# A change to a kernel

A Trainium2 kernel in raw Bass. Each change is traced through the code before it is run; then its result is given, and at the end why.

## The inputs

From the reference program:

~~~python
D_MODEL = 1024
BATCH = 1
SEQ = 512
DEPTH = 1
D_MIX = D_MODEL
ATT_HEADS = 8
ATT_KV_HEADS = 2
ATT_HEAD_DIM = 64
ATT_GROUP = ATT_HEADS // ATT_KV_HEADS
WINDOW = 128
ATT_BLOCK = WINDOW
ROPE_THETA = 10000.0
MLSTM_HEADS = 4
MLSTM_V_DIM = D_MIX // 2 // MLSTM_HEADS
MLSTM_QK_DIM = MLSTM_V_DIM // 2
MLSTM_CHUNK = 64
CONV_WIDTH = 4
F_BIAS_LO = 3.0
F_BIAS_HI = 6.0
PEER_HEADS = 8
PEER_KEYS = 128
PEER_EXPERTS = PEER_KEYS * PEER_KEYS
PEER_QUERY_DIM = 256
PEER_HALF = PEER_QUERY_DIM // 2
PEER_TOPK = 16
PEER_BLOCK = 64
N_MOD = 6
NORM_EPS = 1e-6
ATT_WIDTH = ATT_HEADS * ATT_HEAD_DIM
ATT_KV_WIDTH = ATT_KV_HEADS * ATT_HEAD_DIM
MLSTM_QK_WIDTH = MLSTM_HEADS * MLSTM_QK_DIM
MLSTM_WIDTH = MLSTM_HEADS * MLSTM_V_DIM
IN_SIZES = (ATT_WIDTH, ATT_KV_WIDTH, ATT_KV_WIDTH, MLSTM_QK_WIDTH, MLSTM_QK_WIDTH, MLSTM_WIDTH, MLSTM_HEADS, MLSTM_HEADS, MLSTM_WIDTH)
IN_SPLITS = tuple(int(s) for s in np.cumsum(IN_SIZES)[:-1])
D_IN = int(sum(IN_SIZES))
~~~

The reference program's inputs, by name, type and shape:

~~~text
x: float32 [1, 512, 1024]
c: float32 [1, 1024]
positions: int32 [1, 512]
w_mod: float32 [1, 1024, 6144]
b_mod: float32 [1, 6144]
g_pre_mix: float32 [1, 1024]
g_post_mix: float32 [1, 1024]
w_in: float32 [1, 1024, 2312]
conv_w: float32 [1, 4, 512]
b_igate: float32 [1, 4]
b_fgate: float32 [1, 4]
mlstm_norm_g: float32 [1, 4, 128]
att_sinks: float32 [1, 8]
w_out: float32 [1, 1024, 1024]
g_pre_ffn: float32 [1, 1024]
g_post_ffn: float32 [1, 1024]
peer_wq: float32 [1, 1024, 2048]
peer_keys1: float32 [1, 8, 128, 128]
peer_keys2: float32 [1, 8, 128, 128]
peer_u: float32 [1, 16384, 1024]
peer_v: float32 [1, 16384, 1024]
~~~

## The kernel

This version passes the check below. Parts that the changes do not touch are left out, as marked.

~~~python
from contextlib import ExitStack
import concourse.bass as bass
from concourse import mybir
F32 = mybir.dt.float32
F32R = mybir.dt.float32r
I32 = mybir.dt.int32
U32 = mybir.dt.uint32
ALU = mybir.AluOpType
ACT = mybir.ActivationFunctionType
AX = mybir.AxisListType.X
P = 128
T = 512
NT = T // P
D = 1024
DC = D // P
HEADS, KV, DH = 8, 2, 64
GROUP = HEADS // KV
MH, MV, MQ = 4, 128, 64
TAPS = 4
# ... lines 20 to 25 stand in the diff
C_AQ, C_AK, C_MQ, C_MV, C_MI, C_MF, C_MO, C_END = 0, 512, 768, 1280, 1792, 1796, 1800, 2312
SHIFT1, SCALE1, GATE1, SHIFT2, SCALE2, GATE2 = range(6)
PH, PK, PTOP = 8, 128, 16
NE = PK * PK
NBLK = NE // P
CAND = [(a, b) for a in range(PTOP) for b in range(PTOP) if (a + 1) * (b + 1) <= PTOP]
NCAND = len(CAND)
K = PH * PTOP
NA, NB = P, 64
T0 = NA + NB
TD = T - T0
KB = K * NB // P
GT = 4
GSTEPS = TD // GT
TB = 20
NTB = TD // TB
BG = 8
# ... lines 43 to 70 left out
        for it, n in spread(STEPS_OF[t], range(SEL_AT[t] + 1, ends[t] + 1)).items():
# ... lines 72 to 83 left out
class Chain:
    def __init__(self, eng, sem):
        self.eng, self.sem, self.n = eng, sem, 0
    def put(self, ins):
        self.n += 1
        ins.then_inc(self.sem, 1)
    def wait(self):
        self.eng.wait_ge(self.sem, self.n)
# ... lines 92 to 94 left out
class Banks:
# ... lines 96 to 101 left out
    def wait_free(self, pe, *name):
        k = self.number[name]
        if k >= self.n:
            pe.wait_ge(self.free[k % self.n], k // self.n)
    def wait_full(self, eng, *name):
        k = self.number[name]
        eng.wait_ge(self.full[k % self.n], k // self.n + 1)
    def wait_released(self, eng, *name):
        k = self.number[name]
        eng.wait_ge(self.free[k % self.n], k // self.n + 1)
    def done(self, ins, *name):
        ins.then_inc(self.full[self.number[name] % self.n], 1)
    def release(self, ins, *name):
        ins.then_inc(self.free[self.number[name] % self.n], 1)
def rsqrt(nc, step, y, a, half_a, t):
    step(nc.vector.tensor_scalar(t.bitcast(U32), a.bitcast(U32), 1, None, ALU.logical_shift_right))
# ... lines 118 to 125 stand in the diff
    with ExitStack() as ctx:
        def sb(name, shape, dt=F32):
            return ctx.enter_context(nc.sbuf_tensor(name, shape, dt))
        def sem(name):
            return ctx.enter_context(nc.semaphore(name))
        mods = [("mod", s, h) for h in range(2) for s in (SCALE1, SHIFT1)]
        mods += [("mod", s, h) for s in (GATE1, SCALE2, SHIFT2, GATE2) for h in range(2)]
        mod_no = {m: i for i, m in enumerate(mods)}
        EARLY, BESIDE = 3, 10
        slabs = mods[0:2] + [("in", C_MQ)] + mods[2:EARLY] + [("in", C_AQ), ("in", C_AK), ("in", C_MV), ("in", C_MO)]
        slabs += mods[BESIDE:] + [("out", h) for h in range(2)]
        NW = 3
        slab_no = {s: i for i, s in enumerate(slabs)}
# ... lines 139 to 144 left out
        order = [("rows",)] + [("xT", c) for c in range(DC)]
        order += [("modc", SCALE1, 0), ("modc", SHIFT1, 0)]
        order += [("mq", j) for j in range(4)] + [("modc", SCALE1, 1), ("modc", SHIFT1, 1)]
        order += [(k, t) for k in ("aq", "kv") for t in range(NT)]
        order += modg(GATE1) + [("gi",), ("gf",)] + [("mv", t) for t in range(NT)] + [("modc", SCALE2, h) for h in range(2)]
        order += [("qT", t) for t in range(NT)] + [("kT",), ("gcol",)] + [("rb", h) for h in range(MH)]
        order += scores(0) + mscore(0) + [("modc", SHIFT2, h) for h in range(2)] + [("mo", 0)] + scores(1) + [("mo", 1)]
        order += probsT(0) + av_of(0) + mvalue(0) + mscore(1) + [("mo", 2)]
        order += scores(2) + probsT(1) + av_of(1) + mvalue(1) + mscore(2) + [("mo", 3)]
        order += scores(3) + probsT(2) + av_of(2) + mvalue(2) + mscore(3) + modg(GATE2)
        order += probsT(3) + av_of(3) + mvalue(3)
# ... lines 156 to 167 stand in the diff
        pos_i = sb("pos_i", [P, NT], I32)
        pos = sb("pos", [P, NT])
        inv_freq = sb("inv_freq", [P, DH // 2])
        sinks = sb("sinks", [P, HEADS])
        g_post = sb("g_post", [P, D])
        gg1 = sb("gg1", [P, D])
# ... lines 174 to 210 left out
        den = sb("den", [P, 4])
        bank_full = [sem(f"bank_full{i}") for i in range(8)]
        bank_free = [sem(f"bank_free{i}") for i in range(8)]
        bk = Banks(psum, order, bank_full, bank_free)
        slab_in = [sem(f"slab_in{i}") for i in range(NW)]
# ... lines 216 to 228 stand in the diff
        def att_turned(copy, eng, n, g):
            bk.wait_full(eng, "av", n, g)
            src = bk("av", n, g).rearrange("p (c i q) -> p c i q", i=2, q=P)
            for i in range(2):
                rows_ = slice(i * DH, (i + 1) * DH)
                ins = copy(att_T[rows_, 2 * g:2 * g + 2, n * P:(n + 1) * P], src[rows_, :, i, :])
            bk.release(ins, "av", n, g)
        def x_new(t):
            return late[:, t * D:(t + 1) * D]
        @block.sync
        def _(sp):
            for t in range(NT):
                sp.dma_start(x_sb[:, t, :], A["x"][0, t * P:(t + 1) * P, :]).then_inc(x_in[t], 16)
            sp.dma_start(rows[0:48, :], A["b_mod"][0].rearrange("(r p) -> r p", p=P)).then_inc(S["rows_in"], 16)
            sp.dma_start(rows[48:56, :], A["g_pre_mix"][0].rearrange("(r p) -> r p", p=P)).then_inc(S["rows_in"], 16)
            sp.dma_start(rows[56:64, :], A["g_pre_ffn"][0].rearrange("(r p) -> r p", p=P)).then_inc(S["rows_in"], 16)
            sp.dma_start(rows[64:80, :], A["conv_w"][0].rearrange("j (r p) -> (j r) p", p=P)).then_inc(S["rows_in"], 16)
            sp.dma_start(rows[80:88, :], A["c"][0].rearrange("(r p) -> r p", p=P)).then_inc(S["rows_in"], 16)
            for n, name in enumerate(slabs):
                if n >= NW:
                    old = slabs[n - NW]
                    if old[0] != "mod":
                        bk.wait_full(sp, *last_use[old])
                    else:
                        sp.wait_ge(S["mods_made"], mod_no[old] + 1)
                if name[0] == "mod":
                    src, c0, w = A["w_mod"], name[1] * D + name[2] * 512, 512
                elif name[0] == "in":
                    src, c0 = A["w_in"], name[1]
                    w = {C_MQ: 512, C_AQ: 512, C_AK: 256, C_MV: 520, C_MO: 512}[c0]
                else:
                    src, c0, w = A["w_out"], name[1] * 512, 512
                sp.dma_start(slab_of(name)[:, :, 0:w],
                             src[0, :, c0:c0 + w].rearrange("(c p) n -> p c n", p=P)).then_inc(slab_in[n % NW], 16)
# ... lines 263 to 268 stand in the diff
            pool.dma_start(pos_i[:], A["positions"][0].rearrange("(t p) -> p t", p=P), allow_slow_non_contiguous=True).then_inc(S["small_in"], 16)
            pool.dma_start(bias_if[:, 0:1], A["b_igate"].rearrange("a h -> h a"), allow_slow_non_contiguous=True).then_inc(S["small_in"], 16)
            pool.dma_start(bias_if[:, 1:2], A["b_fgate"].rearrange("a h -> h a"), allow_slow_non_contiguous=True).then_inc(S["small_in"], 16)
            step(nc.gpsimd.memset(ident[:], 0.0))
            nc.gpsimd.affine_select(out=ident[:], in_=ident[:], compare_op=ALU.not_equal, fill=1.0, base=0,
# ... lines 274 to 287 left out
            for name in mods[EARLY:BESIDE]:
                if mod_no[name] > EARLY:
                    pool.wait_ge(S["mods_made"], mod_no[name])
# ... lines 291 to 300 left out
        def _(pe):
            mm, tr = nc.tensor.matmul, nc.tensor.transpose
# ... lines 303 to 311 left out
            def mod_columns(s, h):
                bk.wait_free(pe, "modc", s, h)
                pe.wait_ge(S["mods_made"], mod_no[("mod", s, h)] + 1)
# ... lines 315 to 318 left out
            def mod_rows(s):
                for h in range(2):
                    pe.wait_ge(S["mods_made"], mod_no[("mod", s, h)] + 1)
# ... lines 322 to 329 left out
            for half in range(2):
# ... lines 331 to 333 left out
                pe.wait_ge(S["hT_ready"], 4 * half + 4)
# ... lines 335 to 371 left out
            for t in range(NT):
                pe.wait_ge(S["qrot_done"], t + 1)
# ... lines 374 to 377 left out
            pe.wait_ge(S["krot_done"], NT)
# ... lines 379 to 404 left out
            def att_values(n):
                pe.wait_ge(S["att_normed"], n + 1)
# ... lines 407 to 416 left out
                pe.wait_ge(S["v_done"], NT)
# ... lines 418 to 482 left out
            def h2_T(t):
                pe.wait_ge(S["xn2_ready"], t + 1)
                for i in range(2):
                    bk.wait_free(pe, "h2T", t, i)
                    for k in range(4):
                        c = 4 * i + k
                        last = tr(bk("h2T", t, i)[:, k * P:(k + 1) * P], x_new(t)[:, c * P:(c + 1) * P], ident[:])
                    bk.done(last, "h2T", t, i)
# ... lines 491 to 497 left out
            pe.wait_ge(S["mh_done"], 1)
            for c in range(4, DC):
                mix_T(c)
            for c in range(4, DC):
                bk.wait_released(pe, "mixT", c)
            for t in range(2):
                out_product(t, range(4, DC))
# ... lines 505 to 512 stand in the diff
            step = Chain(act, S["act_chain"])
            for dst, src in ((inv_freq, A["inv_freq"]), (sinks, A["att_sinks"][0]), (gg1, A["b_mod"][0, GATE1 * D:(GATE1 + 1) * D]),
                             (g_post, A["g_post_mix"][0]), (gg2, A["b_mod"][0, GATE2 * D:(GATE2 + 1) * D]),
                             (m_norm, A["mlstm_norm_g"][0].rearrange("h v -> (h v)"))):
                act.dma_start(dst[:], src.partition_broadcast(P)).then_inc(S["bc_in"], 16)
            for c in range(DC):
                bk.wait_full(act, "xT", c)
                ins = func(hT[:, c, :], bk("xT", c), ACT.Copy)
                bk.release(ins, "xT", c)
# ... lines 522 to 532 left out
            func(gate[:, E_, :], gate[:, E_, :], ACT.Exp, scale=-1.0).then_inc(S["f_exp"], 1)
# ... lines 534 to 540 left out
            act.wait_ge(S["mods_made"], BESIDE)
# ... lines 542 to 545 left out
            act.dma_start(g_post[:], A["g_post_ffn"][0].partition_broadcast(P)).then_inc(S["g_post2_in"], 16)
            func(em[:], gcol[:, :, 4:8], ACT.Exp, scale=-1.0).then_inc(S["em_done"], 1)
            def att_exp(n):
                act.wait_ge(S["att_max"], n + 1)
                keys = P if n == 0 else 2 * P
# ... lines 551 to 553 left out
                func(mx[:, n % 2, 4, :], mx[:, n % 2, 2, :], ACT.Exp).then_inc(S["att_exp"], 1)
# ... lines 555 to 566 left out
            def decays(h):
                act.wait_ge(S["diag_done"], h + 1)
                for s in range(NT):
# ... lines 570 to 576 left out
                    ins.then_inc(S["decay_done"], 1)
# ... lines 578 to 597 left out
            func(o_gate[:], o_gate[:], ACT.Sigmoid).then_inc(S["o_gate_done"], 1)
# ... lines 599 to 602 left out
            def mix_squares(t):
                for h in range(2):
                    bk.wait_full(act, "out", h, t)
                    func(sc[:, 0, 0:2, :], bk("out", h, t).rearrange("p (a b) -> p a b", a=2), ACT.Square,
                         accum_out=stat[:, 0, 2 * t + h:2 * t + h + 1]).then_inc(S["mix_sq"], 1)
                    act.wait_ge(S["mix_sq"], 2 * t + h + 1)
            def h2_modulated(t, i):
                bk.wait_full(act, "h2T", t, i)
                for k in range(4):
                    c = 4 * i + k
                    ins = func(hT[:, c, t * P:(t + 1) * P], bk("h2T", t, i)[:, k * P:(k + 1) * P], ACT.Identity,
                               scale=cols[:, SCALE2 * 8 + c:SCALE2 * 8 + c + 1], bias=cols[:, SHIFT2 * 8 + c:SHIFT2 * 8 + c + 1])
                bk.release(ins, "h2T", t, i)
            for t in range(3):
                mix_squares(t)
            for t in range(3):
                for i in range(2):
# ... lines 620 to 625 stand in the diff
            v = nc.vector
            step = Chain(dve, S["dve_chain"])
            def mean_to_rstd(width, n, at=0):
                row = lambda i: stat[:, i, at:at + n]
                step(v.tensor_scalar(row(2), row(0), 1.0 / width, EPS, ALU.mult, ALU.add))
                rsqrt(nc, step, row(1), row(2), row(3), row(4))
            for t in range(NT):
                dve.wait_ge(x_in[t], 16)
                step(v.tensor_tensor_reduce(out=both[:, t, :], in0=x_sb[:, t, :], in1=x_sb[:, t, :], scale=1.0, scalar=0.0,
                                            op0=ALU.mult, op1=ALU.add, accum_out=stat[:, 0, t:t + 1]))
            mean_to_rstd(D, NT)
# ... lines 637 to 639 left out
            ins = v.tensor_copy(cols[:, 0:88], bk("rows")[:, 0:88])
            bk.release(ins, "rows")
            bk.wait_released(dve, "rows")
            def mod_sum_of(k):
                name, dst = mods[k], mod_sum[:, k % 4, :]
# ... lines 645 to 653 left out
                for c in range(1, DC):
# ... lines 655 to 658 left out
                    else:
                        ins.then_inc(S["mods_made"], 1)
# ... lines 661 to 670 left out
            def mod_row(s, dst, g):
                for half in range(2):
                    at = slice(half * 512, half * 512 + 512)
                    bk.wait_full(dve, "modg", s, half)
                    ins = v.tensor_tensor(dst[:, at], bk("modg", s, half), dst[:, at], ALU.add)
                    bk.release(ins, "modg", s, half)
                    bk.wait_released(dve, "modg", s, half)
                    step(v.tensor_tensor(dst[:, at], dst[:, at], g[:, at], ALU.mult))
            for h in range(2):
# ... lines 680 to 684 left out
                for c in range(4 * h, 4 * h + 4):
                    bk.wait_released(dve, "xT", c)
                    v.tensor_scalar(hT[:, c, :], hT[:, c, :], cols[:, 8 * SCALE1 + c:8 * SCALE1 + c + 1],
                                    cols[:, 8 * SHIFT1 + c:8 * SHIFT1 + c + 1], ALU.mult, ALU.add).then_inc(S["hT_ready"], 1)
# ... lines 689 to 729 left out
            for t in range(NT):
                bk.wait_full(dve, "aq", t)
                src = bk("aq", t).rearrange("p (g j d) -> p g j d", g=KV, j=GROUP)
                dst = q_rot[:, t, :].rearrange("p (j g d) -> p g j d", g=KV, j=GROUP)
# ... lines 734 to 743 left out
                for g in range(KV):
                    ins = v.tensor_tensor(dst[:, g, :, :], dst[:, g, :, :], tmp[:, g, :, :], ALU.add)
                    if g == KV - 1:
                        ins.then_inc(S["qrot_done"], 1)
                        dve.wait_ge(S["qrot_done"], t + 1)
# ... lines 749 to 751 left out
            for t in range(NT):
                bk.wait_full(dve, "kv", t)
                src = bk("kv", t)[:, 0:P].rearrange("p (g d) -> p g d", g=KV)
                dst = k_rot[:, t, :].rearrange("p (g d) -> p g d", g=KV)
# ... lines 756 to 758 left out
                v.tensor_copy(v_att[:, t, :, :, :], bk("kv", t)[:, P:2 * P].rearrange("p (g d) -> p g d", g=KV).unsqueeze(2)
                              .broadcast_to([P, KV, 2, DH])).then_inc(S["v_done"], 1)
# ... lines 761 to 763 left out
                v.tensor_tensor(dst, dst, tmp, ALU.add).then_inc(S["krot_done"], 1)
                dve.wait_ge(S["krot_done"], t + 1)
# ... lines 766 to 801 left out
            def att_soft(n):
                keys = P if n == 0 else 2 * P
# ... lines 804 to 820 left out
                v.tensor_tensor(m[:, 2, :], sinks[:], m[:, 0, :], ALU.subtract).then_inc(S["att_max"], 1)
            def att_norm(n):
                keys = P if n == 0 else 2 * P
                m = mx[:, n % 2, :, :]
                dve.wait_ge(S["att_exp"], n + 1)
                step(v.tensor_tensor(m[:, 5, :], m[:, 3, :], m[:, 4, :], ALU.add))
                step(v.reciprocal(m[:, 5, :], m[:, 5, :]))
                v.tensor_tensor(sc[:, n % 2, :, 0:keys], sc[:, n % 2, :, 0:keys],
                                m[:, 5, :].unsqueeze(2).broadcast_to([P, HEADS, keys]), ALU.mult).then_inc(S["att_normed"], 1)
# ... lines 830 to 841 left out
            def mlstm_weights(h):
                if h >= 2:
                    bk.wait_full(dve, "mv2", h - 2, 1)
                for s in range(NT):
                    n = T - s * P
                    bk.wait_full(dve, "ms", h, s)
                    dve.wait_ge(S["decay_done"], NT * h + s + 1)
# ... lines 849 to 886 left out
            dve.wait_ge(S["g_post2_in"], 16)
# ... lines 888 to 899 left out
            dve.wait_ge(S["o_gate_done"], 1)
            v.tensor_tensor(wide, wide, o_gate[:], ALU.mult).then_inc(S["mh_done"], 1)
            for t in range(NT):
                dve.wait_ge(S["mix_sq"], 2 * t + 2)
# ... lines 904 to 917 left out
                v.tensor_scalar(x_new(t), x_sb[:, t, :], stat[:, 1, 12 + t:13 + t], None, ALU.mult).then_inc(S["xn2_ready"], 1)
            bk.wait_full(dve, "h2T", 3, 1)
            for c in range(4, DC):
                ins = v.tensor_scalar(hT[:, c, 3 * P:T], bk("h2T", 3, 1)[:, (c - 4) * P:(c - 3) * P],
                                      cols[:, SCALE2 * 8 + c:SCALE2 * 8 + c + 1], cols[:, SHIFT2 * 8 + c:SHIFT2 * 8 + c + 1],
                                      ALU.mult, ALU.add)
# ... lines 924 to 935 left out
    step.wait()
    for values, indices, src, spare in rows:
        step.put(v.max_index(indices[:, 8:16], values[:, 8:16], spare))
    step.wait()
RECTS = [(0, 1, 0, 8), (1, 1, 0, 4), (2, 2, 0, 2), (4, 4, 0, 1),
# ... lines 941 to 947 stand in the diff
            return ctx.enter_context(nc.sbuf_tensor(name, shape, dt))
# ... lines 949 to 961 stand in the diff
        rest = sb("rest", [P, NT, P])
# ... lines 963 to 980 stand in the diff
                sp.dma_start(keep["ring"][:, n, :], A["peer_u"][0, n * P:(n + 1) * P, :]).then_inc(keep["u_in"][n], 16)
        @block.scalar
        def _(act):
            func = nc.scalar.activation
            for c in range(0, DC, 2):
                func(hH[:, c:c + 2, :], hT[:, c:c + 2, :], ACT.Copy).then_inc(h_hi, 1)
            def high(s):
                act.wait_ge(wq_in[s % 2], 16 * (s // 2 + 1))
# ... lines 989 to 1005 stand in the diff
                if m >= 2:
                    bk.wait_full(act, "s", m - 2)
                bk.release(func(qT[:, m % 2, :], bk("q", m), ACT.Copy), "q", m)
                if m % 2 and m // 2 + 2 < M // 2:
                    high(m // 2 + 2)
        @block.gpsimd
        def _(pool):
            for s in range(M // 2):
                pool.wait_ge(wq_hi, s + 1)
                nc.gpsimd.tensor_tensor(wqL[:, s % 2, :, :], wq[:, s % 2, :, :], wqH[:, s % 2, :, :].bitcast(F32),
                                        ALU.subtract).then_inc(wq_lo, 1)
        @block.vector
# ... lines 1018 to 1023 stand in the diff
            for m in range(M):
                bk.wait_full(dve, "s", m)
                ins = v.tensor_copy(s_all[:, m, :, :], bk("s", m).rearrange("p (t k) -> p t k", t=NT))
                bk.release(ins, "s", m)
                bk.wait_released(dve, "s", m)
                if m < M - LATE:
# ... lines 1030 to 1044 stand in the diff
                bk.wait_free(pe, "q", m)
                at = slice((m % 2) * P, (m % 2) * P + P)
                for c in range(DC):
                    if m == 0:
                        pe.wait_ge(h_lo, c // 2 + 1)
                    for h in (hH, hL):
                        mm(bk("q", m), wqH[:, s % 2, c, at], h[:, c, :], start=(c == 0 and h is hH), stop=False)
                pe.wait_ge(wq_lo, s + 1)
                for c in range(DC):
# ... lines 1054 to 1070 stand in the diff
                              start=True, stop=True)
                bk.done(last, "s", m)
def peer_block(nc, A, keep, s_all, S_dram, G_dram, out):
    x_sb, gg2, ident, hH, hL, h_rows = (keep[n] for n in ("x", "gg2", "ident", "hH", "hL", "h_rows"))
    val, idx, ub = keep["val"], keep["idx"], keep["ring"]
    with ExitStack() as ctx:
        def sb(name, shape, dt=F32):
            return ctx.enter_context(nc.sbuf_tensor(name, shape, dt))
        def sem(name):
            return ctx.enter_context(nc.semaphore(name))
        def sems(name, n):
            return [sem(f"{name}{i}") for i in range(n)]
        M = 2 * PH
        pool_a = s_all[:].rearrange("p m t k -> p (m t k)")
        vb = pool_a[:, 0:4 * D].rearrange("p (q d) -> p q d", q=RING)
        onehot = pool_a[:, 0:NHOT * GT * 2 * P].rearrange("p (b k i n) -> p b k i n", b=NHOT, k=GT, i=2)
        y0 = pool_a[:, 4 * D:6 * D].rearrange("p (i d) -> p i d", i=2)
        hit_of = lambda nh, n: pool_a[:, 4 * D:4 * D + nh * 8 * n].rearrange("p (a k n) -> p a k n", a=nh, k=8)
        work = pool_a[:, 4 * D + 32 * NCAND:4 * D + (32 + PH) * NCAND].rearrange("p (a n) -> p a n", a=PH)
# ... lines 1090 to 1097 stand in the diff
        aHL = sb("a_hi_lo", [P, 2, TD, 2], F32R)
        s_in = sb("s_in", [P, RING, TD])
        spare = s_in[:].rearrange("p q t -> p (q t)")
        both = spare[:, 0:M * NCAND].rearrange("p (x n) -> p x n", x=M)
        cv, ci = both[:, 0:PH, :], both[:, PH:M, :]
        posf, chosen = (spare[:, 2 * PH * NCAND + i * K:2 * PH * NCAND + (i + 1) * K].rearrange("p (h k) -> p h k", h=PH) for i in range(2))
        dots = sb("dots", [P, K + KB])
        coef = sb("coef", [P, K + KB])
        eidx = sb("eidx", [P, K + KB], U32)
        gate_b = sb("gate_b", [P, KB])
        top = sb("top", [P, NT, PH, PTOP])
        pos = sb("top_pos", [P, PH, PTOP], U32)
# ... lines 1110 to 1116 stand in the diff
        stat = sb("y_stat", [P, 5, 8])
        y = ub
        yc, sq = vb[:, 1, :], vb[:, 0, 0:512]
        ps = ctx.enter_context(nc.psum_tensor("peer_psum", [P, 8, 512], F32))
        uT_of = lambda b: ps[:, 2 * b:2 * b + 2, :].rearrange("p a n -> p (a n)")
        y_bank = lambda g, h: ps[:, 2 * g + h, :]
        rows_in, s_stored, g_stored, g_in = sems("rows_in", RG), sems("s_stored", 2), sems("g_stored", 2), sems("g_in", 2)
        u_in, v_in, s_loaded, out_done = keep["u_in"], sems("v_in", RING), sems("s_loaded", RING), sems("out_done", NT)
        (iota_ready, consts, chain, top_ready, gate_exp, sel_ready, selT_full, selT_done, hot_dve, g_full,
         g_staged, eidx_ready, eidx_b_in, hb_in, row_done, dots_gelu, coef_ready) = (sem(n) for n in (
# ... lines 1127 to 1129 left out
        (u_turned, half_turned, u_high, u_less, u_low, u_low_late, ua_high, ua_low, ub_high, ub_low, u_done, s_ready, v_hi, v_lo, v_done,
         a_ready, a_hi, a_lo, yc_done, folded, y_sq, out_ready) = (sem(n) for n in (
             "u_turned", "half_turned", "u_high", "u_less", "u_low", "u_low_late", "ua_high", "ua_low", "ub_high", "ub_low", "u_done", "s_ready",
             "v_hi", "v_lo", "v_done", "a_ready", "a_hi", "a_lo", "yc_done", "folded", "y_sq", "out_ready"))
        def rows_of(j):
            q = j % RG
            return keep["hT"][:].rearrange("p (q a) t -> p q (a t)", q=4)[:, q, :] if q < 4 else more_rows[:, q - 4, :]
# ... lines 1137 to 1140 left out
        def wait_slot(eng, w):
            if w == 0:
                eng.wait_ge(u_done, LEAD)
            elif w < NF - 1:
                eng.wait_ge(v_done, w)
            elif w == NF - 1:
                eng.wait_ge(u_done, NBLK)
            else:
                eng.wait_ge(v_done, w - 1)
        block = ctx.enter_context(nc.Block())
        @block.sync
        def _(sp):
            def load_u(n):
                sp.dma_start(ub[:, n % RING, :], A["peer_u"][0, n * P:(n + 1) * P, :]).then_inc(u_in[n % RING], 16)
            def load_v(w):
                sp.dma_start(vb[:, w % RING, :], A["peer_v"][0, ORDER[w] * P:(ORDER[w] + 1) * P, :]).then_inc(v_in[w % RING], 16)
            def load_g(i):
                sp.dma_start(gbuf[:, i % 2, :, :, :].rearrange("p q b t -> p (q b t)"),
                             G_dram[ORDER[BG * i] // BG].rearrange("p q n -> p (q n)")).then_inc(g_in[i % 2], 16)
            sp.dma_start(keep["h_rows_b"][NB:P, :], keep["h_rows_b"][0:NB, :]).then_inc(hb_in, 16)
            for it in range(LEAD):
                sp.wait_ge(u_turned, it + 1)
                load_u(it + RING)
                for m in STEPS[it]:
                    if m % (TB // GT) == TB // GT - 1:
                        q = m // (TB // GT)
                        sp.wait_ge(g_staged, m + 1)
                        sp.dma_start(G_dram[:, :, q:q + 1, :].rearrange("g p a n -> p g (a n)"),
                                     stage[:, q % 2, :, :].rearrange("p (g i) t -> p g (i t)", g=NBG)).then_inc(g_stored[q % 2], 16)
                if it == G_END + 2:
                    for i in range(2):
                        sp.wait_ge(g_stored[i], 16 * (NTB // 2))
                    load_g(0)
                if it >= LEAD - 2:
                    sp.wait_ge(g_full, GSTEPS)
# ... lines 1176 to 1179 left out
            for i in range(2):
                sp.wait_ge(s_stored[i], 16 * (LEAD // 2))
            for n in range(LEAD, END):
                if n + RING < NBLK:
                    sp.wait_ge(u_turned, n + 1)
                    load_u(n + RING)
                w = n - LEAD - 1
                if 0 <= w and w + RING < NBLK:
                    sp.wait_ge(a_ready, w + 1)
                    if w + RING >= NF:
                        sp.dma_start(s_in[:, w % RING, :], S_dram[ORDER[w + RING]]).then_inc(s_loaded[w % RING], 16)
                    if w % BG == BG - 1 and w // BG + 2 < NBG:
                        load_g(w // BG + 2)
                    sp.wait_ge(v_lo, w + 1)
                    load_v(w + RING)
            for i, t in enumerate(TILES):
                sp.wait_ge(out_ready, i + 1)
                sp.dma_start(out[0, t * P:(t + 1) * P, :], y[:, t, :]).then_inc(out_done[t], 16)
            for t in range(NT):
                sp.wait_ge(out_done[t], 16)
        @block.gpsimd
        def _(pool):
            nc.gpsimd.iota(iota_i[:], pattern=[[1, P]], base=0, channel_multiplier=0).then_inc(iota_ready, 1)
            pool.wait_ge(eidx_ready, 1)
            for j in range(NROWS):
                if j == EIDX_B_AT:
                    pool.wait_ge(eidx_ready, 2)
                    pool.dma_start(eidx[NB:P, K:K + KB], chosen_u[0:NB, 0, KB:K]).then_inc(eidx_b_in, 16)
                if j == K:
                    pool.wait_ge(eidx_b_in, 16)
                if j == K + 1:
                    pool.wait_ge(sel_ready, 2)
                    pool.dma_start(gate_b[NB:P, :], top[0:NB, 1, :, :].rearrange("p h k -> p (h k)")[:, KB:K]).then_inc(eidx_b_in, 16)
# ... lines 1213 to 1218 left out
        def _(act):
            func = nc.scalar.activation
            def lead_high(n):
# ... lines 1222 to 1224 left out
                func(H[:, n % 2, :], uT_of(n % 2), ACT.Copy).then_inc(u_high, 1)
            def lead_low(n):
                act.wait_ge(u_less, n + 1)
                func(L[:, n % 2, :], uT_of(n % 2), ACT.Copy).then_inc(u_low, 1)
            def gelu(n, bank):
# ... lines 1230 to 1234 left out
                func(act_out[:, n % 2, :], ps[:, bank, 0:TD], ACT.Gelu).then_inc(s_ready, 1)
            def stage_gates(m):
# ... lines 1237 to 1240 left out
                func(stage[:, q % 2, :, t0:t0 + GT], ps[:, 6 + m % 2, :].rearrange("p (i t) -> p i t", t=GT), ACT.Copy).then_inc(g_staged, 1)
            def value_high(w):
                act.wait_ge(v_in[w % RING], 16 * (w // RING + 1))
                wait_slot(act, w)
                func(H[:, slot_of(w), :], vb[:, w % RING, :], ACT.Copy).then_inc(v_hi, 1)
            func(minus_one[:], ident[:], ACT.Copy, scale=-1.0).then_inc(consts, 1)
# ... lines 1247 to 1262 left out
            for n in range(LEAD, END):
# ... lines 1264 to 1266 left out
                if n < NBLK:
                    act.wait_ge(half_turned, n - LEAD + 1)
                    act.wait_ge(u_done, n)
                    func(H[:, 0, 0:512], ps[:, 6 + n % 2, :], ACT.Copy).then_inc(ua_high, 1)
                if 0 <= w < NBLK and n >= NBLK:
                    value_high(w)
                if 0 <= w < NBLK:
                    act.wait_ge(a_ready, w + 1)
                    if w >= 2:
                        act.wait_ge(v_done, w - 1)
                    func(aHL[:, w % 2, :, 0], a[:, w % 2, :], ACT.Copy).then_inc(a_hi, 1)
                if n < NBLK:
                    act.wait_ge(u_turned, n + 1)
                    func(H[:, 0, 512:D], ps[:, 7 - n % 2, :], ACT.Copy).then_inc(ub_high, 1)
                if 0 <= w < NBLK and n < NBLK:
                    value_high(w)
                for i, last in enumerate((K, K + KB)):
                    if n == TURN_OF[last - 1] + 1:
                        act.wait_ge(row_done, last)
                        func(coef[:, i * K:last], dots[:, i * K:last], ACT.Gelu).then_inc(dots_gelu, 1)
            act.wait_ge(v_done, NBLK)
            act.wait_ge(v_lo, NBLK)
            for h in range(2):
                func(yc[:, h * 512:(h + 1) * 512], y_bank(2, h), ACT.Copy).then_inc(yc_done, 1)
# ... lines 1291 to 1298 left out
        def _(pe):
            mm, tr = nc.tensor.matmul, nc.tensor.transpose
# ... lines 1301 to 1362 left out
            def turn(n, half):
                for c in range(4):
                    last = tr(ps[:, 6 + (n + half) % 2, c * P:(c + 1) * P], ub[:, n % RING, (4 * half + c) * P:(4 * half + c + 1) * P], ident[:])
                last.then_inc((half_turned, u_turned)[half], 1)
            def value(w, part):
# ... lines 1368 to 1376 left out
                else:
# ... lines 1378 to 1389 left out
                    last.then_inc(v_done, 1)
# ... lines 1391 to 1414 left out
            for h in range(2):
                pe.wait_ge(yc_done, h + 1)
                mm(ps[:, 6 + h, :], fold[:, 0:P], y0[:, 1, h * 512:(h + 1) * 512], start=True, stop=False)
                mm(ps[:, 6 + h, :], fold[:, NB:3 * NB], yc[:, h * 512:(h + 1) * 512], start=False, stop=True).then_inc(folded, 1)
        @block.vector
        def _(dve):
# ... lines 1421 to 1432 left out
            def take_row():
# ... lines 1434 to 1436 left out
                if j == K:
                    dve.wait_ge(hb_in, 16)
                for i, last in enumerate((K, K + KB)):
                    if j == K + KB + i * K:
                        dve.wait_ge(dots_gelu, i + 1)
                        if i == 0:
                            g = top[:, 0, :, :].rearrange("p h k -> p (h k)")
                        else:
                            dve.wait_ge(eidx_b_in, 32)
                            g = gate_b[:]
                        v.tensor_tensor(coef[:, i * K:last], coef[:, i * K:last], g, ALU.mult).then_inc(coef_ready, 1)
# ... lines 1448 to 1454 stand in the diff
                i, c = (0 if k < K else 1), coef[:, k:k + 1]
                if k in (0, K):
                    v.tensor_scalar(y0[:, i, :], rows_of(j), c, None, ALU.mult).then_inc(row_done, 1)
                else:
                    dve.wait_ge(row_done, j)
                    v.scalar_tensor_tensor(out=y0[:, i, :], in0=rows_of(j), scalar=c, in1=y0[:, i, :],
# ... lines 1461 to 1471 left out
            def choice_turned(t):
# ... lines 1473 to 1475 left out
                v.tensor_copy(selT[:, :, at], ps[:, 6, 0:3 * P].rearrange("p (i t) -> p i t", i=3)[:, :, c0:c0 + n]).then_inc(selT_done, 1)
# ... lines 1477 to 1518 left out
            for t in range(NT):
# ... lines 1520 to 1546 left out
                if t == 0:
                    v.tensor_copy(eidx[:, 0:K], slots).then_inc(eidx_ready, 1)
# ... lines 1549 to 1572 left out
            for n in range(LEAD, END):
# ... lines 1574 to 1578 left out
                if 0 <= w < NBLK:
# ... lines 1580 to 1586 left out
                    dve.wait_ge(g_in[g], 16 * (w // (2 * BG) + 1))
                    if w >= 2:
                        dve.wait_ge(a_hi, w - 1)
                    v.tensor_tensor(a[:, w % 2, :].rearrange("p (q t) -> p q t", t=TB), src.rearrange("p (q t) -> p q t", t=TB),
                                    gbuf[:, g, :, w % BG, :], ALU.mult).then_inc(a_ready, 1)
                if n < NBLK:
# ... lines 1593 to 1596 left out
                    v.tensor_tensor(L[:, 0, 512:D], ps[:, 7 - n % 2, :], H[:, 0, 512:D].bitcast(F32), ALU.subtract).then_inc(ub_low, 1)
# ... lines 1598 to 1615 left out
            for i, t in enumerate(TILES):
                for h in range(2):
                    dve.wait_ge(y_sq, 2 * i + h + 1)
                    step.put(v.tensor_tensor(y[:, t, h * 512:(h + 1) * 512], y_of(t, h), gg2[:, h * 512:(h + 1) * 512], ALU.mult))
            step(v.tensor_reduce(stat[:, 1, 0:NT], stat[:, 0, :].rearrange("p (t h) -> p t h", t=NT), AX, ALU.add))
            step(v.tensor_scalar(stat[:, 2, 0:NT], stat[:, 1, 0:NT], 1.0 / D, EPS, ALU.mult, ALU.add))
            rsqrt(nc, step, stat[:, 1, 0:NT], stat[:, 2, 0:NT], stat[:, 3, 0:NT], stat[:, 4, 0:NT])
            for i, t in enumerate(TILES):
                v.scalar_tensor_tensor(out=y[:, t, :], in0=y[:, t, :], scalar=stat[:, 1, i:i + 1], in1=x_sb[:, t, :],
                                       op0=ALU.mult, op1=ALU.add).then_inc(out_ready, 1)
def build(nc, A, out):
    with ExitStack() as ctx:
# ... lines 1628 to 1634 stand in the diff
        s_all = sb("s_all", [P, 2 * PH, NT, P])
        keep["ring"] = sb("ring", [P, RING, D])
# ... lines 1637 to 1644 stand in the diff
        peer_block(nc, A, keep, s_all, S_dram, G_dram, out)
_INS = ["x", "c", "positions", "w_mod", "b_mod", "g_pre_mix", "g_post_mix", "w_in", "conv_w", "b_igate", "b_fgate",
        "mlstm_norm_g", "att_sinks", "w_out", "g_pre_ffn", "g_post_ffn", "peer_wq", "peer_keys1", "peer_keys2",
        "peer_u", "peer_v"]
def kernel(**inputs):
# ... lines 1650 to 1653 left out
    arrays, A = {}, {}
    for name in _INS:
        a = np.ascontiguousarray(inputs[name])
        arrays[f"in_{name}"] = a
        A[name] = nc.dram_tensor(f"in_{name}", a.shape, mybir.dt.from_np(a.dtype), kind="ExternalInput").ap()
    inv = np.float32(10000.0) ** (-np.arange(0, DH, 2, dtype=np.float32) / np.float32(DH))
    arrays["in_inv_freq"] = inv.astype(np.float32)
    A["inv_freq"] = nc.dram_tensor("in_inv_freq", inv.shape, F32, kind="ExternalInput").ap()
# ... lines 1662 to 1665 left out
~~~

## The check

Each version is built for the chip and then run in the instruction-level simulator with its race detector on. The run must end, and the outputs must be finite and agree with the reference within bounds. A version can fail by a data race, a semaphore race, a deadlock, NaN or inf, wrong values, a read of memory that it has not written, or a refusal by the build. The simulator fills memory that was never written with NaN and refuses most reads of bytes that still belong to an earlier tile.

## Change 1, to the kernel above

~~~diff
--- before.py
+++ after.py
@@ -20,6 +20,7 @@
 NEG = -1.0e30
 EPS = 1e-6
 PI = 3.141592653589793
+SLAB = 8 * 520
 TWO_PI_HI, TWO_PI_MID = 6.28125, 0.0019350051879882812
 TWO_PI_LO = 2 * PI - TWO_PI_HI - TWO_PI_MID
 ROUND = 12582912.0
@@ -118,8 +119,11 @@
     step(nc.vector.tensor_scalar(y.bitcast(I32), t.bitcast(I32), -1.0, float(0x5F3759DF), ALU.mult, ALU.add))
     step(nc.vector.tensor_scalar(half_a, a, -0.5, None, ALU.mult))
     for _ in range(3):
-        step(nc.vector.tensor_tensor(t, y, y, ALU.mult))
-        step(nc.vector.tensor_tensor(t, t, half_a, ALU.mult))
+        if y.shape[1] == 1:
+            step(nc.vector.scalar_tensor_tensor(out=t, in0=y, scalar=half_a, in1=y, op0=ALU.mult, op1=ALU.mult))
+        else:
+            step(nc.vector.tensor_tensor(t, y, y, ALU.mult))
+            step(nc.vector.tensor_tensor(t, t, half_a, ALU.mult))
         step(nc.vector.scalar_tensor_tensor(out=y, in0=t, scalar=1.5, in1=y, op0=ALU.add, op1=ALU.mult))
 def mix_block(nc, A, keep):
     x_sb, hT, ident, cols, gg2 = keep["x"], keep["hT"], keep["ident"], keep["cols"], keep["gg2"]
@@ -156,12 +160,14 @@
         out_of = lambda t: [("out", h, t) for h in range(2)]
         h2T_of = lambda t: [("h2T", t, i) for i in range(2)]
         order += out_of(0) + out_of(1) + [("mixT", c) for c in range(4, 8)]
-        order += out_of(2) + h2T_of(0) + out_of(3) + h2T_of(1) + h2T_of(2) + h2T_of(3)
+        order += out_of(2) + h2T_of(0) + out_of(3) + h2T_of(1) + h2T_of(2)
+        order += [("keys", i) for i in range(4)] + [("h", i) for i in range(4)] + h2T_of(3)
         last_use = {("in", C_MQ): ("mq", 3), ("in", C_AQ): ("aq", 3), ("in", C_AK): ("kv", 3),
                     ("in", C_MV): ("mv", 3), ("in", C_MO): ("mo", 3)}
         last_use |= {("out", h): ("out", h, 3) for h in range(2)}
         psum = ctx.enter_context(nc.psum_tensor("mix_psum", [P, 8, 512], F32))
-        slab = sb("slab", [P, NW, DC, 520])
+        slab = [keep["lot"][:, i * SLAB:(i + 1) * SLAB].rearrange("p (c n) -> p c n", c=DC) for i in range(2)]
+        slab.append(sb("slab", [P, DC, 520]))
         ones = sb("ones", [P, P])
         mod_sum = sb("mod_sum", [P, 4, 512])
         bias_if = sb("bias_if", [MH, 2])
@@ -216,13 +222,13 @@
         x_in = [sem(f"x_in{i}") for i in range(NT)]
         names = ("rows_in bc_in small_in dve_chain act_chain pool_chain consts xn_ready mods_made beside_in angles trig_done "
                  "hT_ready f_abs f_exp f_ln gates_done diag_done em_done conv_pad conv_done silu_e mqk_ready "
-                 "g_post2_in decay_done qrot_done krot_done v_done att_max att_exp att_normed mh_done o_gate_done mix_sq xn2_ready").split()
+                 "g_post2_in decay_done qrot_done krot_done v_done att_max att_exp att_normed mh_done o_gate_done mix_sq xn2_ready keys_in").split()
         S = {n: sem(n) for n in names}
         block = ctx.enter_context(nc.Block())
         def slab_of(name):
             if name[0] == "mod" and EARLY <= mod_no[name] < BESIDE:
                 return x_sb[:].rearrange("p t (i n) -> p (t i) n", i=2)
-            return slab[:, slab_no[name] % NW, :, :]
+            return slab[slab_no[name] % NW]
         def wait_slab(pe, name):
             n = slab_no[name]
             pe.wait_ge(slab_in[n % NW], 16 * (n // NW + 1))
@@ -263,6 +269,14 @@
             sp.wait_ge(S["decay_done"], MH * NT)
             for t in range(NT):
                 sp.dma_start(x_sb[:, t, :], A["x"][0, t * P:(t + 1) * P, :]).then_inc(x_in[t], 16)
+            sp.wait_ge(S["mods_made"], len(mods))
+            for s in range(2):
+                sp.dma_start(keep["wq"][:, s, :, :], A["peer_wq"][0, :, s * 2 * P:(s + 1) * 2 * P]
+                             .rearrange("(c p) n -> p c n", p=P)).then_inc(keep["wq_in"][s], 16)
+            bk.wait_full(sp, "out", 0, 3)
+            for half, name in enumerate(("peer_keys1", "peer_keys2")):
+                sp.dma_start(keep["keys"].rearrange("p (h two) d -> p h two d", two=2)[:, :, half, :],
+                             A[name][0].rearrange("h k d -> k h d")).then_inc(S["keys_in"], 16)
         @block.gpsimd
         def _(pool):
             step = Chain(pool, S["pool_chain"])
@@ -505,8 +519,22 @@
             out_product(2, range(DC))
             h2_T(0)
             out_product(3, range(DC))
-            for t in range(1, NT):
+            for t in range(1, 3):
                 h2_T(t)
+            pe.wait_ge(S["keys_in"], 32)
+            for i in range(4):
+                bk.wait_free(pe, "keys", i)
+                for k in range(4):
+                    last = tr(bk("keys", i)[:, k * P:(k + 1) * P], keep["keys"][:, 4 * i + k, :], ident[:])
+                bk.done(last, "keys", i)
+            for t, n in ((0, NA), (1, NB)):
+                for i in range(2):
+                    bk.wait_released(pe, "h2T", t, i)
+                    bk.wait_free(pe, "h", 2 * t + i)
+                    for k in range(4):
+                        last = tr(bk("h", 2 * t + i)[0:n, k * P:(k + 1) * P], hT[:, 4 * i + k, t * P:t * P + n], ident[:])
+                    bk.done(last, "h", 2 * t + i)
+            h2_T(3)
         @block.scalar
         def _(act):
             func = nc.scalar.activation
@@ -620,6 +648,13 @@
                     h2_modulated(t, i)
                 if t == 0:
                     mix_squares(3)
+            for i in range(4):
+                bk.wait_full(act, "keys", i)
+                bk.release(func(keep["keysT"][:, 4 * i:4 * i + 4, :], bk("keys", i).rearrange("p (m k) -> p m k", m=4), ACT.Copy), "keys", i)
+            for j, (t, n) in enumerate(((0, NA), (0, NA), (1, NB), (1, NB))):
+                bk.wait_full(act, "h", j)
+                dst = (keep["h_rows"], keep["h_rows_b"])[t]
+                bk.release(func(dst[0:n, (j % 2) * 512:(j % 2) * 512 + 512], bk("h", j)[0:n, :], ACT.Copy), "h", j)
             h2_modulated(3, 0)
         @block.vector
         def _(dve):
@@ -941,7 +976,7 @@
          (0, 1, 8, 8), (1, 1, 4, 4), (2, 1, 2, 3), (3, 1, 2, 2), (4, 1, 1, 2), (5, 3, 1, 1), (8, 8, 0, 1)]
 FIRST = sum(nr * nb for r, nr, b0, nb in RECTS[:4])
 def query_block(nc, A, keep, s_all):
-    hT, ident, hH, hL, h_rows = keep["hT"], keep["ident"], keep["hH"], keep["hL"], keep["h_rows"]
+    hT, hH, hL, keysT, wq, wq_in = keep["hT"], keep["hH"], keep["hL"], keep["keysT"], keep["wq"], keep["wq_in"]
     val, idx = keep["val"], keep["idx"]
     with ExitStack() as ctx:
         def sb(name, shape, dt=F32):
@@ -949,13 +984,10 @@
         def sem(name):
             return ctx.enter_context(nc.semaphore(name))
         M = 2 * PH
-        order = [("h", i) for i in range(2)] + [("hb", i) for i in range(2)] + [("q", 0)] + [("keys", i) for i in range(4)]
+        order = [("q", 0)]
         for m in range(M):
             order += ([("q", m + 1)] if m + 1 < M else []) + [("s", m)]
         psum = ctx.enter_context(nc.psum_tensor("query_psum", [P, 8, 512], F32))
-        keys = sb("keys", [P, M, P])
-        keysT = sb("keysT", [P, M, P])
-        wq = sb("wq", [P, 2, DC, 2 * P])
         wqH = sb("wqH", [P, 2, DC, 2 * P], F32R)
         wqL = sb("wqL", [P, 2, DC, 2 * P], F32R)
         qT = sb("peer_qT", [P, 2, T])
@@ -963,18 +995,12 @@
         bank_full = [sem(f"q_bank_full{i}") for i in range(8)]
         bank_free = [sem(f"q_bank_free{i}") for i in range(8)]
         bk = Banks(psum, order, bank_full, bank_free)
-        wq_in = [sem(f"wq_in{i}") for i in range(2)]
-        keys_in, h_hi, h_lo, wq_hi, wq_lo, top_chain = (sem(n) for n in ("keys_in", "h_hi", "h_lo", "wq_hi", "wq_lo", "q_top_chain"))
+        h_hi, h_lo, wq_hi, wq_lo, top_chain = (sem(n) for n in ("h_hi", "h_lo", "wq_hi", "wq_lo", "q_top_chain"))
         block = ctx.enter_context(nc.Block())
         @block.sync
         def _(sp):
-            for s in range(M // 2):
-                if s == 1:
-                    for half, name in enumerate(("peer_keys1", "peer_keys2")):
-                        sp.dma_start(keys[:].rearrange("p (h two) d -> p h two d", two=2)[:, :, half, :],
-                                     A[name][0].rearrange("h k d -> k h d")).then_inc(keys_in, 16)
-                if s >= 2:
-                    sp.wait_ge(wq_lo, s - 1)
+            for s in range(2, M // 2):
+                sp.wait_ge(wq_lo, s - 1)
                 sp.dma_start(wq[:, s % 2, :, :], A["peer_wq"][0, :, s * 2 * P:(s + 1) * 2 * P]
                              .rearrange("(c p) n -> p c n", p=P)).then_inc(wq_in[s % 2], 16)
             for n in range(RING):
@@ -989,17 +1015,6 @@
                 if s >= 2:
                     bk.wait_full(act, "q", 2 * s - 3)
                 func(wqH[:, s % 2, :, :], wq[:, s % 2, :, :], ACT.Copy).then_inc(wq_hi, 1)
-            high(0)
-            for i in range(2):
-                bk.wait_full(act, "h", i)
-                bk.release(func(h_rows[:, i * 512:(i + 1) * 512], bk("h", i), ACT.Copy), "h", i)
-            for i in range(2):
-                bk.wait_full(act, "hb", i)
-                bk.release(func(keep["h_rows_b"][0:NB, i * 512:(i + 1) * 512], bk("hb", i)[0:NB, :], ACT.Copy), "hb", i)
-            for i in range(4):
-                bk.wait_full(act, "keys", i)
-                ins = func(keysT[:, 4 * i:4 * i + 4, :], bk("keys", i).rearrange("p (m k) -> p m k", m=4), ACT.Copy)
-                bk.release(ins, "keys", i)
             high(1)
             for m in range(M):
                 bk.wait_full(act, "q", m)
@@ -1018,6 +1033,8 @@
         def _(dve):
             v = nc.vector
             step = Chain(dve, top_chain)
+            dve.wait_ge(wq_in[0], 16)
+            v.tensor_copy(wqH[:, 0, :, :], wq[:, 0, :, :]).then_inc(wq_hi, 1)
             for c in range(0, DC, 2):
                 dve.wait_ge(h_hi, c // 2 + 1)
                 v.tensor_tensor(hL[:, c:c + 2, :], hT[:, c:c + 2, :], hH[:, c:c + 2, :].bitcast(F32), ALU.subtract).then_inc(h_lo, 1)
@@ -1030,15 +1047,7 @@
                     largest(v, step, [(val[:, t, 0, m, :], idx[:, t, m, :], s_all[:, m, t, :], rest[:, t, :]) for t in range(NT)])
         @block.tensor
         def _(pe):
-            mm, tr = nc.tensor.matmul, nc.tensor.transpose
-            for i in range(2):
-                for k in range(4):
-                    last = tr(bk("h", i)[:, k * P:(k + 1) * P], hT[:, 4 * i + k, 0:P], ident[:])
-                bk.done(last, "h", i)
-            for i in range(2):
-                for k in range(4):
-                    last = tr(bk("hb", i)[0:NB, k * P:(k + 1) * P], hT[:, 4 * i + k, NA:NA + NB], ident[:])
-                bk.done(last, "hb", i)
+            mm = nc.tensor.matmul
             def query(m):
                 s = m // 2
                 pe.wait_ge(wq_hi, s + 1)
@@ -1054,17 +1063,10 @@
                     last = mm(bk("q", m), wqL[:, s % 2, c, at], hH[:, c, :], start=False, stop=(c == DC - 1))
                 bk.done(last, "q", m)
             query(0)
-            pe.wait_ge(keys_in, 32)
-            for i in range(4):
-                bk.wait_free(pe, "keys", i)
-                for k in range(4):
-                    last = tr(bk("keys", i)[:, k * P:(k + 1) * P], keys[:, 4 * i + k, :], ident[:])
-                bk.done(last, "keys", i)
             for m in range(M):
                 if m + 1 < M:
                     query(m + 1)
                 bk.wait_released(pe, "q", m)
-                bk.wait_released(pe, "keys", m // 4)
                 bk.wait_free(pe, "s", m)
                 for t in range(NT):
                     last = mm(bk("s", m)[:, t * P:(t + 1) * P], qT[:, m % 2, t * P:(t + 1) * P], keysT[:, m, :],
@@ -1090,8 +1092,8 @@
         act_out = pool_a[:, 6 * D:6 * D + 2 * TD].rearrange("p (b t) -> p b t", b=2)
         a = pool_a[:, 6 * D + 2 * TD:6 * D + 4 * TD].rearrange("p (b t) -> p b t", b=2)
         fold = pool_a[:, 6 * D + 4 * TD + 4 * P:6 * D + 4 * TD + 4 * P + 3 * NB]
-        stage = sb("stage", [P, 2, NBLK, TB])
-        gbuf = stage[:].rearrange("p g i t -> p g (i t)").rearrange("p g (q b t) -> p g q b t", q=NTB, b=BG)
+        stage = keep["lot"][:, 0:2 * NBLK * TB].rearrange("p (b n t) -> p b n t", b=2, n=NBLK)
+        gbuf = stage.rearrange("p g i t -> p g (i t)").rearrange("p g (q b t) -> p g q b t", q=NTB, b=BG)
         more_rows = sb("more_rows", [P, RG - 4, D])
         H = sb("hi_slots", [P, 2, D], F32R)
         L = sb("lo_slots", [P, 2, D], F32R)
@@ -1110,7 +1112,7 @@
         chosen_u = sb("chosen_u", [P, 2, K], U32)
         tsum = sb("tsum", [P, 2, NT, PH])
         sel = sb("sel", [P, NT - 1, 2, K])
-        selT = sb("selT", [P, 3, TD])
+        selT = keep["lot"][:, 2 * NBLK * TB:2 * NBLK * TB + 3 * TD].rearrange("p (i t) -> p i t", i=3)
         iota_i = sb("iota_i", [P, P], I32)
         iota = sb("iota", [P, P])
         minus_one = sb("minus_one", [P, P], F32R)
@@ -1448,7 +1450,7 @@
                         dve.wait_ge(coef_ready, i + 1)
                 dve.wait_ge(rows_in[j % RG], 16 * (j // RG + 1))
                 if j < K + KB:
-                    v.tensor_tensor_reduce(out=rows_of(j), in0=rows_of(j), in1=(h_rows if j < K else keep["h_rows_b"])[:], scale=1.0,
+                    v.tensor_tensor_reduce(out=rows_of(j), in0=rows_of(j), in1=(h_rows if j < K else keep["h_rows_b"]), scale=1.0,
                                            scalar=0.0, op0=ALU.mult, op1=ALU.add, accum_out=dots[:, j:j + 1]).then_inc(row_done, 1)
                     return
                 k = j - K - KB
@@ -1628,7 +1630,12 @@
         def sb(name, shape, dt=F32):
             return ctx.enter_context(nc.sbuf_tensor(name, shape, dt))
         keep = dict(x=sb("x_sb", [P, NT, D]), hT=sb("hT", [P, DC, T]), ident=sb("ident", [P, P]),
-                    cols=sb("cols", [P, 88]), gg2=sb("gg2", [P, D]))
+                    cols=sb("cols", [P, 88]), gg2=sb("gg2", [P, D]), lot=sb("lot", [P, 2 * SLAB]))
+        lot = keep["lot"]
+        keep["wq"] = lot[:, 0:DC * 4 * P].rearrange("p (b c n) -> p b c n", b=2, c=DC)
+        keep["keysT"], keep["keys"] = (lot[:, SLAB + i * 2048:SLAB + (i + 1) * 2048].rearrange("p (m k) -> p m k", k=P) for i in range(2))
+        keep["h_rows"], keep["h_rows_b"] = (lot[:, SLAB + 2048 + i * D:SLAB + 2048 + (i + 1) * D] for i in range(2))
+        keep["wq_in"] = [ctx.enter_context(nc.semaphore(f"wq_in{i}")) for i in range(2)]
         S_dram = nc.dram_tensor("gelu_table", (LEAD, P, TD), F32, kind="Internal").ap()
         G_dram = nc.dram_tensor("gate_table", (NBG, P, NTB, BG * TB), F32, kind="Internal").ap()
         mix_block(nc, A, keep)
@@ -1637,8 +1644,6 @@
         keep["u_in"] = [ctx.enter_context(nc.semaphore(f"u_in{i}")) for i in range(RING)]
         keep["hH"] = sb("hH", [P, DC, T], F32R)
         keep["hL"] = sb("hL", [P, DC, T], F32R)
-        keep["h_rows"] = sb("h_rows", [P, D])
-        keep["h_rows_b"] = sb("h_rows_b", [P, D])
         keep["val"] = sb("val", [P, NT, 2, 2 * PH, PTOP])
         keep["idx"] = sb("idx", [P, NT, 2 * PH, PTOP], U32)
         query_block(nc, A, keep, s_all)
~~~

### Trace

1. The hunks, in the diff's order.
 - `SLAB = 8 * 520` is 4160 floats.
 - `rsqrt`: a fused form when `y.shape[1] == 1`.
 - Mix `order`: 4 "keys" and 4 "h" entries go in before `h2T_of(3)`. `slab` slots 0 and 1 become views of `lot`; slot 2 stays its own tensor.
 - `keys_in` is added, and `slab_of` indexes a list.
 - Mix SP: loads of `wq` (s = 0, 1) and of the keys.
 - Mix PE: transposes into "keys" and "h" before `h2_T(3)`. Mix ACT: copies to `keysT`, `h_rows`, `h_rows_b` before `h2_modulated(3, 0)`.
 - Query: these parts are removed, the SP loop starts at s = 2, ACT loses `high(0)`, and DVE gains the copy to `wqH[:, 0]` with an increment of `wq_hi`.
 - Peer: `stage`, `gbuf` and `selT` become views of `lot`; `[:]` is dropped from the h rows.
 - `build`: `lot` and its views, and an outer `wq_in`.

2. The fused `rsqrt` step computes (y * half_a) * y with a [P, 1] scalar. Each producer goes through `step`, a Chain whose waits also cover `half_a`. The Trainium skill's VectorE page warns that a [P, 1] scalar read straight after its writer is stale without a semaphore. Here `half_a` is itself written through a `step(...)` call, as printed, so the operand is legal and the value equals the old one up to rounding.

3. Layout of `lot` (8320 floats). Slot 0 is 0:4160 and slot 1 is 4160:8320. `wq` is 0:4096, `keysT` 4160:6208, `keys` 6208:8256, `h_rows` 6208:7232, `h_rows_b` 7232:8256. In the peer block `stage` is 2*128*20 = 5120, so 0:5120, and `selT` is 3*320 = 960, so 5120:6080. Since 6080 is below 6208, the h rows survive.

4. Does the `wq` load overwrite a live slab? `mods` has 12 entries, and `slabs` is mod0, mod1, MQ, mod2, AQ, AK, MV, MO, mod10, mod11, out0, out1. Slot 0 therefore holds entries 0, 3, 6 and 9, the last being mod11. SP waits `S["mods_made"]` for 12, and mod11 is number 11, so its sum has been made. MV was already passed through `bk.wait_full(sp, *last_use[old])` before mod11 was loaded. Closed.

5. Does the keys load overwrite slot 1 while out0 is read? Slot 1 holds entries 1, 4, 7 and 10, so out0 is last. `bk.wait_full(sp, "out", 0, 3)` is the use that `last_use` names for it. PE forms t = 3 after t = 0, 1, 2, so all earlier reads of out0 lie before it. Both key loads count to 32, and PE waits `S["keys_in"], 32`, so no intermediate value is trusted.

6. `h_rows` lies on `keys`. ACT writes it after `bk.wait_full(act, "h", 0)`, and PE issues the "h" transposes after all 16 key transposes. The Trainium skill's TensorE page says matmuls start and complete in program order, so the keys have been read. Closed.

7. Banks. Let out(2, 0) be number b. Then h2T(0) is b+2, 3; out(3) is b+4, 5; h2T(1) is b+6, 7; h2T(2) is b+8, 9; keys are b+10..13; h are b+14..17; h2T(3) is b+18, 19.
 - keys 0 and 1 wait for h2T(0); keys 2 and 3 wait for out(3). The h entries wait for h2T(1) and h2T(2), and h2T(3) waits for keys 0 and 1.
 - ACT does `h2_modulated` for t = 0, 1, 2 and `mix_squares(3)` before the keys copies, so each release can come. PE's order matches ACT's.
 - DVE's `xn2_ready` for t = 3 needs only `mix_sq` 8 among the printed waits. No cycle appears.

8. Are the "h" transposes reading finished hT? `bk.wait_released(pe, "h2T", t, i)` precedes the read of chunks 4i..4i+3, and ACT's release sits on the last of its four writes on a FIFO engine. Shapes for t = 1: input [128, 64], output [64, 128] in `[0:n, ...]`. Correct.

9. `wq_in` counts. Mix puts 16 on each of `wq_in[0]` and `wq_in[1]`. Query s = 2 raises the first to 32, and `high(2)` waits 16*(2//2+1) = 32. Consistent. `keysT` is written in the earlier block by ACT, so dropping the "keys" release wait in query leaves no unwritten read; its producers sit in the previous Block.

10. `wq_hi`. Formerly only ACT incremented it, in the order s = 0, 1, 2, so value k named slabs 0..k-1. Now DVE does:
 `dve.wait_ge(wq_in[0], 16)`, then `v.tensor_copy(wqH[:, 0, :, :], wq[:, 0, :, :]).then_inc(wq_hi, 1)`.
 ACT does four `hH` copies and then `high(1)`, which waits `wq_in[1]` for 16 and ends with `.then_inc(wq_hi, 1)` on `wqH[:, 1]`.
 PE in `query(0)` does `pe.wait_ge(wq_hi, 1)` and reads `wqH[:, 0]`. Pool at s = 0 does `pool.wait_ge(wq_hi, 1)` and reads `wqH[:, 0]` too.

11. Can ACT's increment be the first? Its path has `hH` copies that wait on nothing from DVE, then `wq_in[1]`; the `bk.wait_full` inside `high` applies only for s >= 2. DVE's path has only `wq_in[0]`. The two loads were issued one after the other, but ACT and DVE are separate queues. No wait joins DVE's copy to `high(1)` in either direction.

12. So value 1 can come from DVE (slab 0 ready) or from ACT (slab 1 ready, slab 0 perhaps not). In the second case PE multiplies by an unwritten `wqH[:, 0]`. On likely timing DVE's single copy finishes before ACT's four copies plus one, so the data would usually be right. The order is nevertheless unproved, and the wait can be met by different increments.

13. Does a later trip have this fault? For s = 1 the wait is 2, which needs both increments. For s = 2 `high(2)` waits for "q" 1, which follows PE's wait of 1 only, yet it comes after `high(1)` on ACT. Then the value 2 could be ACT's two increments without DVE's, the same flaw continued; the threshold 1 is met first.

14. Other items. DVE's copy to F32R is an ordinary cast in SBUF. `stage` and `selT` are written in the peer block by ACT and DVE before they are read there. Space in the peer block: `stage` 20480, `selT` 3840 and the h rows 8192 go, 32512 B in all, against 33280 B for `lot`. That is 768 B more; the full total cannot be formed, with constants such as `RING` and `RG` left out.

15. Weighing: layout, banks, slab reuse and counts hold. The one fault is the shared `wq_hi`, with increments from DVE and ACT that nothing orders, met by the first `query(0)` wait and Pool's first wait. It does not depend on an unlucky schedule for the race detector to see it, while an NaN or wrong data would need ACT to win. The small space growth is the remaining risk. The forecast is a semaphore race on `wq_hi`.

Verdict before the run: it fails with a semaphore race (chance of passing: 10 in 100).

### Result

The version failed with a semaphore race.

~~~text
SemaphoreRace: PE (I-2816) waits for semaphore $183 wq_hi >= 1, which can be met by DVE (I-2420) (incremented it to 1) and also by Activation (I-2334) (incremented it to 2): on hardware the wait may pass after either.
~~~

## Trying a fix

Step 11 found it: in the message DVE (I-2420) brings `wq_hi` to 1 and Activation (I-2334), from `high(1)`, to 2, unordered, while PE (I-2816) waits for 1. One repair orders ACT's first increment after DVE's; this serves Pool's first wait too.

~~~diff
--- before.py
+++ after.py
@@ -1016,4 +1016,5 @@
                     bk.wait_full(act, "q", 2 * s - 3)
                 func(wqH[:, s % 2, :, :], wq[:, s % 2, :, :], ACT.Copy).then_inc(wq_hi, 1)
+            act.wait_ge(wq_hi, 1)
             high(1)
             for m in range(M):
~~~

ACT's wait can be met only by DVE, since every ACT increment comes behind it. Value 1 then names slab 0 and value 2 slab 1, for PE and Pool alike. No cycle arises: DVE's copy waits only for `wq_in[0]`, loaded in the earlier block. No count or space total changes. The remaining risk is a second fault in the new layout or in the left-out lines, hidden by the first. Chance of passing: 83 in 100.

The patched version passed the check.

The run confirms that ordering ACT's first increment after DVE's satisfies the check; the patched version was not run on a chip. The patch cures the fault: each value of `wq_hi` again names one slab, for PE and Pool alike. It gives up one overlap: ACT's cast of slab 1 can no longer start before DVE's copy of slab 0 has ended.

## Why change 1 failed

The rule that decides the case: an increment that a wait for at least a count did not count is safe if it is ordered after that wait, or after the increments that the wait counted. ACT's first increment was ordered after neither. The kernel before the change was safe because `high` on ACT alone incremented `wq_hi`, in slab order. The added wait puts ACT's increments after the one that the first waits count.

On a chip PE is partly shielded: `pe.wait_ge(h_lo, c // 2 + 1)` precedes its first matmul, and DVE raises `h_lo` only after its copy in queue order. Pool has no such shield: after its own wait of 1 it reads `wqH[:, 0]`, so an ACT increment arriving first would give wrong `wqL`. That schedule was not run, and it is unlikely by timing, but the code allows it.

The trace in hindsight. Steps 10 and 11 decided it, with the right cause.

Step 12, "PE multiplies by an unwritten `wqH[:, 0]`": false as stated. PE's first matmul also waits for `h_lo` >= 1, which DVE raises after the copy on its FIFO queue. Pool is the reader left exposed.

Step 13, "ACT's two increments without DVE's": false. `high(2)` waits for "q" 1, which follows `query(0)`, and that needs `h_lo` 4 from DVE, raised after the copy.

Step 2 rested on left-out lines for the Chain call, and step 7 on DVE's omitted releases for "out". The patched version keeps the fused `rsqrt`, `lot` and the new bank order and passes, so those doubts, space included, are settled as far as the check goes.

To carry over. When one producer of a counted semaphore is moved to another engine, check for each wait that every increment it does not count is ordered after that wait or after the increments that it counts; where one is ordered after neither and can meet the wait in place of a counted one, the threshold no longer names one buffer. Check each waiter's other waits separately, since one may be shielded and another not.
